# Transformer layers with attention, pooling, convolution, memory and gated feed-forward blocks

A Trainium2 kernel in Tile, and a series of changes to it. Each change is traced through the code, then its result is given.

The kernel keeps 512 tokens as four 128-row fp32 tiles in `self.x` and runs mixer, memory and feed-forward phases over them. Each phase reads `hT`, a normalised and transposed copy of the tokens held as a high and a low part, and `mm3` forms each product from three matmuls that accumulate in PSUM. `ending` adds a phase's output to `self.x` tile by tile and queues the next phase's `prenorm` in `self.late`; `ready(t)` runs queued entries from the front until tile `t` is done. Tiles come from pools whose tags share a fixed number of slots, and semaphores are generated from the order in which the code reads and writes each tile. In the last layer that runs `ffn1`, `reorder` permutes the rows of `self.x` through DRAM, and `ffn1` permutes its activations to match.

## The inputs

The reference program's inputs, by name, type and shape:

~~~text
x: float32 [1, 512, 1024]
mem: float32 [1, 256, 1024]
positions: int32 [1, 512]
norm_mix_pre: float32 [2, 1024]
norm_mix_post: float32 [2, 1024]
w_in: float32 [2, 1024, 6912]
pool_w: float32 [2, 4, 96, 96]
pool_scale: float32 [2, 384]
conv_b_w: float32 [2, 3, 384]
w_branch_a: float32 [2, 384, 1024]
w_branch_b: float32 [2, 384, 1024]
w_branch_c: float32 [2, 256, 1024]
w_out: float32 [2, 1024, 1024]
norm_mem_pre: float32 [2, 1024]
norm_mem_post: float32 [2, 1024]
norm_memkv: float32 [2, 1024]
w_mq: float32 [2, 1024, 512]
w_mkv: float32 [2, 1024, 1024]
w_mo: float32 [2, 512, 1024]
norm_ffn_pre: float32 [2, 1024]
norm_ffn_post: float32 [2, 1024]
w_up: float32 [2, 1024, 5632]
conv_ffn_w: float32 [2, 3, 2816]
w_down: float32 [2, 2816, 1024]
c_2: float32 [1, 1024]
ctx_2: float32 [1, 256, 1024]
c_ctx_2: float32 [1024]
ada_w_2: float32 [2, 1024, 6144]
ada_b_2: float32 [2, 6144]
norm_g_2: float32 [2, 4, 1024]
ffn_w13_2: float32 [2, 1024, 5632]
ffn_w2_2: float32 [2, 2816, 1024]
ab_w_in_2: float32 [1, 1024, 2304]
ab_w_out_2: float32 [1, 1024, 1024]
ab_sink_2: float32 [1, 8]
diff_lambda_2: float32 [1, 4, 64]
diff_subln_g_2: float32 [1, 128]
mla_w_in_2: float32 [1, 1024, 672]
mla_q_norm_g_2: float32 [1, 384]
mla_kv_norm_g_2: float32 [1, 256]
mla_wq_b_2: float32 [1, 384, 1536]
mla_wkv_b_2: float32 [1, 256, 2048]
mla_w_out_2: float32 [1, 1024, 1024]
~~~

## The kernel

This version passes the check below. Parts that the changes do not touch are left out, as marked.

~~~python
import math
from contextlib import ExitStack
import numpy as np
import concourse.bass as bass
import concourse.tile as tile
from concourse import mybir
from concourse.masks import make_identity
from concourse._compat import with_exitstack
F32 = mybir.dt.float32
R = mybir.dt.float32r
BF = mybir.dt.bfloat16
I32 = mybir.dt.int32
AF = mybir.ActivationFunctionType
ALU = mybir.AluOpType
AX = mybir.AxisListType
PSUM = bass.MemoryType.PSUM
P = 128
S = 512
D = 1024
KC = D // P
DEPTH = 2
NF = 22
EPS = 1e-6
FAR = 1e30
NT = S // P
def f32(ap):
    return ap.bitcast(F32)
class Fill:
    def __init__(self):
        self.gens, self.owed = [], 0.0
    def add(self, key, gen):
        self.gens.append((key, gen))
# ... lines 33 to 38 left out
    def run(self, ns):
        self.owed += ns
        while self.gens and self.owed > 0:
            self.owed -= self._one()
    def need(self, key):
        while any(k == key for k, _ in self.gens):
            self._one()
        self.owed = min(self.owed, 0.0)
    def drain(self):
        while self.gens:
            self._one()
def drain(gen):
    for _ in gen:
        pass
class Net:
    def __init__(self, tc, ctx, I, out):
# ... lines 55 to 58 left out
        self.ident = self.const.tile([P, P], F32, name="ident")
        make_identity(nc, self.ident)
        self.identb = self.const.tile([P, P], BF, name="identb")
        nc.vector.tensor_copy(self.identb, self.ident)
        self.mhalf = self.const.tile([P, 1], F32, name="mhalf")
        nc.vector.memset(self.mhalf, -0.5)
    def pool(self, ctx, name, bufs=1, **kw):
        return ctx.enter_context(self.tc.tile_pool(name=name, bufs=bufs, reuse_waits="tile", **kw))
    def psum_pools(self, ctx, **bufs):
        pool = self.pool(ctx, "psum", space=PSUM)
        self.banks = {tag: (pool, n) for tag, n in bufs.items()}
    def open_ring(self):
        self.ringctx = ExitStack()
        self.psum_pools(self.ringctx, ps=4)
    def psum(self, tag="ps"):
        pool, n = self.banks[tag]
        return pool.tile([P, 2, 512] if tag in ("ps", "S") else [P, 512], F32, name=tag, bufs=n)
    def copy(self, out, in_, scale=1.0):
        return self.nc.scalar.activation(out, in_, AF.Copy, scale=scale)
    def sub(self, out, a, b):
        return self.nc.vector.tensor_tensor(out, a, b, op=ALU.subtract)
    def split(self, hi, lo, src):
        self.copy(hi, src)
        self.sub(lo, src, f32(hi))
    def split_scaled(self, hi, lo, src, s):
        self.copy(hi, src, scale=s)
        self.nc.vector.scalar_tensor_tensor(lo, src, s, f32(hi), op0=ALU.mult, op1=ALU.subtract)
    def wload(self, src, pool=None):
        n = src.shape[1]
        pool = pool or self.wp
        raw = self.rawp.tile([P, 1024], F32, name="raw")
        hi = pool.tile([P, 1024], R, name="whi")
        lo = pool.tile([P, 1024], R, name="wlo")
        self.nc.sync.dma_start(raw[:, :n], src)
        self.split(hi[:, :n], lo[:, :n], raw[:, :n])
        return hi, lo
    def mm3(self, ps, l, r, first, last):
        mm = self.nc.tensor.matmul
        mm(ps, lhsT=l[0], rhs=r[0], start=first, stop=False)
        mm(ps, lhsT=l[0], rhs=r[1], start=False, stop=False)
        mm(ps, lhsT=l[1], rhs=r[0], start=False, stop=last)
    def gain(self, row):
        g = self.gp.tile([P, D], F32, name="g")
        self.nc.sync.dma_start(g, row.partition_broadcast(P))
        return g
    def rstd(self, src, n=D, junk=None):
        nc = self.nc
        s = "" if junk is None else "x"
        if junk is None:
            junk = self.jk.tile([P, D], BF, name="junk")
        ms = self.sm.tile([P, 1], F32, name="ms" + s)
        nc.scalar.activation(junk[:, :n], src, AF.Square, scale=n ** -0.5, accum_out=ms)
        r = self.sm.tile([P, 1], F32, name="rstd" + s)
        nc.gpsimd.tensor_scalar(r, ms, 1.0, EPS, op0=ALU.mult, op1=ALU.add)
        nc.gpsimd.tensor_tensor(r, r, self.mhalf, op=ALU.pow)
        return r
# ... lines 115 to 127 left out
    def prenorm(self, x, g, hT, t, shift=None, quick=False):
        h = self.big.tile([P, D], F32, name="big")
# ... lines 130 to 134 left out
    def postnorm(self, x, y, g, psum=False, last=False):
        stt = self.nc.vector.scalar_tensor_tensor
        r = self.rstd(y)
        yg = self.yg.tile([P, D], F32, name="yg")
        if psum and not last:
            stt(yg, y, r, g, op0=ALU.mult, op1=ALU.mult)
            self.nc.gpsimd.tensor_tensor(x, x, yg, op=ALU.add)
            return
        (self.nc.vector if last else self.nc.gpsimd).tensor_tensor(yg, y, g, op=ALU.mult)
        stt(x, yg, r, x, op0=ALU.mult, op1=ALU.add)
    def new_hT(self):
        return (self.hp.tile([P, KC, S], R, name="hThi"), self.hp.tile([P, KC, S], R, name="hTlo"))
    def new_hC(self):
        return (self.hcp.tile([P, KC, 256], R, name="hChi"), self.hcp.tile([P, KC, 256], R, name="hClo"))
    def lead1(self, name, l):
        g = self.gain(self.I[name][l])
        hT = self.new_hT()
        return hT, lambda t: self.prenorm(self.x[t], g, hT, t)
# ... lines 153 to 162 left out
    def ending(self, post, pre, lag=1):
        def epi(t, y):
            if len(self.late) > lag:
                self.late.pop(0)[1]()
            post(t, y)
            if pre:
                self.late.append((t, lambda: pre(t)))
        return epi
    def ready(self, t):
        while any(u == t for u, _ in self.late):
            self.late.pop(0)[1]()
    def projT(self, ps, unit, hT, kcs, col=0, n=S, w=P, off=0, first=True, last=True):
        for i, kc in enumerate(kcs):
            c = off + i * col
            self.mm3(ps, (unit[0][:, c : c + w], unit[1][:, c : c + w]), (hT[0][:, kc, :n], hT[1][:, kc, :n]),
                     first and i == 0, last and i == len(kcs) - 1)
    def out_part(self, acts, wsrc, tiles, yps, first, last, epi):
        units = [self.wload(w) for w in wsrc]
        def part(t, y):
            if first:
                yps[t] = self.yp.tile([P, D], F32, name="y")
# ... lines 184 to 188 left out
        self.out_tiles(acts, units, tiles, part)
    def out_tiles(self, acts, units, tiles, epi):
        for t in tiles:
            ps = self.psum()
            for i, (a, u) in enumerate(zip(acts, units)):
                for hf in range(2):
                    c = slice(hf * 512, hf * 512 + 512)
                    self.mm3(ps[:, hf], self.at(a, t), (u[0][:, c], u[1][:, c]), i == 0, i == len(acts) - 1)
            epi(t, ps.rearrange("p a b -> p (a b)"))
    def open_x(self, src=None):
        self.xctx = ExitStack()
        pool = self.pool(self.xctx, "x", side="right")
        self.x = [pool.tile([P, D], F32, name=f"x{t}") for t in range(4)]
# ... lines 202 to 210 left out
    def open_xc(self):
        self.xcctx = ExitStack()
        pool = self.pool(self.xcctx, "xc", side="right")
        self.xc = [pool.tile([P, D], F32, name=f"xc{t}") for t in range(2)]
        for t in range(2):
            self.nc.sync.dma_start(self.xc[t], self.I["ctx_2"][t * P : (t + 1) * P])
    def rope1(self):
        nc, I = self.nc, self.I
        c = self.c1
        self.cos2 = c.tile([P, 4, 16], F32, name="cos2")
        self.sin2 = c.tile([P, 4, 16], F32, name="sin2")
        with self.tc.tile_pool(name="ropetmp", bufs=1) as tp:
            pi = tp.tile([P, 4], I32, name="pi")
            nc.sync.dma_start(pi, I["positions"].rearrange("o (p b) -> (o p) b", b=4))
            pf = tp.tile([P, 4], F32, name="pf")
            nc.vector.tensor_copy(pf, pi)
            inv = tp.tile([P, 8], F32, name="inv")
            nc.sync.dma_start(inv, I["inv_freq"].partition_broadcast(P))
            r = tp.tile([P, 4, 8], F32, name="r")
# ... lines 230 to 236 left out
            n = tp.tile([P, 4, 8], F32, name="n")
# ... lines 238 to 245 left out
            a = tp.tile([P, 4, 8], F32, name="a")
# ... lines 247 to 252 left out
    def consts1(self):
        nc, I, c = self.nc, self.I, self.c1
        self.mask0 = c.tile([P, 7 * P], BF, name="mask0")
        self.mask12 = c.tile([P, 2 * P], BF, name="mask12")
        with self.tc.tile_pool(name="masktmp", bufs=1) as tp:
            m = tp.tile([P, 9 * P], F32, name="m")
# ... lines 259 to 261 left out
        self.poolc = c.tile([P, 3, 2, 17], F32, name="poolc")
        nc.sync.dma_start(self.poolc, I["poolc"])
    def tok_proj(self, hT, wsrc, tiles, n, evac, nk=KC, tags=("p",)):
        ws = [self.wload(wsrc[u]) for u in range((nk + 1) // 2)]
        tiles, todo = list(tiles), None
        for i, t in enumerate(tiles):
            self.ready(t)
            tag = tags[i % len(tags)]
            ps = (self.psum()[:, 0] if tag == "ps" else self.psum(tag))[:, :n]
            hi, lo = self.at(hT, t)
            for kc in range(nk):
                w, k = ws[kc // 2], kc % 2
                self.mm3(ps, (hi[:, kc], lo[:, kc]),
                         (w[0][:, k * n : k * n + n], w[1][:, k * n : k * n + n]), kc == 0, kc == nk - 1)
                if kc == nk // 2 and t != tiles[-1]:
                    self.ready(tiles[i + 1])
                yield 1.27 * n
            if todo:
                todo()
            r = evac(t, ps)
            todo = r if callable(r) else None
        if todo:
            todo()
    def pipeline(self, items, fill, ns):
        for i in range(len(items) + 3):
            for d in (0, 2, 1, 3):
                if 0 <= i - d < len(items) and items[i - d][d] is not None:
                    items[i - d][d]()
            fill.run(ns)
    def ptile(self):
        self.turn = (self.turn + 1) % 3
        return self.yg.tile([P, D], F32, name="yg") if self.turn == 2 else self.big.tile([P, D], F32, name="big")
    def nmax(self, sv, sink=None):
        nm = self.sm.tile([P, 1], F32, name="nm")
# ... lines 296 to 299 left out
    def exps(self, sv, nm, n, sink=None):
        nc = self.nc
        Pt = self.ptile()[:, :n]
        den = self.sm.tile([P, 1], F32, name="den")
        nc.scalar.activation(Pt, sv, AF.Exp, bias=nm, scale=-1.0, accum_out=den)
        if sink is not None:
            es = self.sm.tile([P, 1], F32, name="es")
# ... lines 307 to 310 left out
    def norm_probs(self, Pt, r):
        self.nc.gpsimd.tensor_scalar(Pt, Pt, r, 1.0, op0=ALU.mult, op1=ALU.mult)
    def probs_T(self, Pt, nk):
        nc = self.nc
        PT = self.ptp.tile([P, 6, P], F32, name="PT")[:, :nk]
# ... lines 316 to 332 left out
    def proj1(self, l, p, hT, g, tags):
        nc, W = self.nc, self.I["w_qkv"]
        tt = nc.vector.tensor_tensor
        for w, name in enumerate("qk"):
            tok = self.work.tile([P, 4, 384], F32, name="tok")
            yield from self.tok_proj(hT, W[l, p, w], range(4), 384, lambda t, ps: self.copy(tok[:, t], ps), tags=tags)
            U = tok.rearrange("p b (h d) -> p b h d", d=64)
            A = self.work.tile([P, 4, 6, 16], F32, name="ropeA")
            B = self.work.tile([P, 4, 6, 16], F32, name="ropeB")
# ... lines 342 to 348 left out
            g[name + "0"] = t0 = self.qk.tile([P, 2, 512], R, name="qk")
            g[name + "12"] = t12 = self.qk.tile([P, 2, 512], F32, name="qk")
# ... lines 351 to 359 left out
        g["v"] = vt = self.work.tile([P, 4, 384], F32, name="vt", bufs=2)
        yield from self.tok_proj(hT, W[l, p, 2], range(4), 384, lambda t, ps: self.copy(vt[:, t], ps), tags=tags)
    def items1(self, p, g, fill, oT):
# ... lines 363 to 365 left out
        def item(b, h):
# ... lines 367 to 382 left out
            def soft():
                st["P"], r = self.exps(st["s"], st["nm"], 768)
                self.norm_probs(st["P"], r)
            def tr():
                sh[b, h] = self.probs_T(st["P"], 6)
            def pv():
# ... lines 389 to 391 left out
                def vs(hh, k):
                    c = hh * 64 + (max(k - 3, 0)) * P
                    return v[:, k if k < 4 else b, c : c + 64]
                self.pv_pair(sh["o"][:, qs], [sh[b, 0], sh[b, 1]], vs)
                if b == 3:
                    self.copy(oT, sh["o"])
            return (qk, soft, tr, pv if h else None)
        return [item(b, h) for b in range(4) for h in range(2)]
    def shifts(self, dst, src, k):
        if k in (1, 2):
            return [(dst[:, k:4, :], src[:, 0 : 4 - k, :]), (dst[:, 0:k, 1:], src[:, 4 - k : 4, : P - 1])]
        j = k // 4
        return [(dst[:, :, j:], src[:, :, : P - j])]
    def heads(self, u, k):
        return u[:, 0:k, 0:1] if k in (1, 2) else u[:, :, 0 : k // 4]
    def conv3(self, c, u, w):
        nc = self.nc
        nc.scalar.activation(c, u, AF.Identity, scale=w[:, 2:3])
        for k in (1, 2):
            for d, s in self.shifts(c, u, k):
                nc.vector.scalar_tensor_tensor(d, s, w[:, 2 - k : 3 - k], d, op0=ALU.mult, op1=ALU.add)
    def conv_branch(self, l, hT, bT):
        nc, I = self.nc, self.I
        cw = self.work.tile([P, 3, 3], F32, name="cw")
        nc.sync.dma_start(cw, I["conv_b_w"][l])
        four = lambda ap: ap.rearrange("p (b j) -> p b j", b=4)
        cv = {}
        for c, i in ((0, 0), (0, 1), (1, 0), (1, 1), (0, 2), (2, 0), (2, 1), (1, 2), (2, 2)):
            ps = self.psum("p")
            yield from self.projT_steps(ps, self.wload(I["w_conv"][l, 3 * c + i]), hT)
            if i < 2:
                t = self.t2.tile([P, 512], F32, name="t2")
            if i == 0:
                self.copy(t, ps)
                u = t
            elif i == 1:
                nc.vector.tensor_tensor(u, u, ps, op=ALU.mult)
                self.conv3(four(t), four(u), cw[:, c])
                cv[c] = t
            else:
                nc.vector.tensor_tensor(bT[c], cv[c], ps, op=ALU.mult)
    def pool_in(self, l, hT, pooled):
        nc, I = self.nc, self.I
        for c in range(3):
            ps = self.psum("p")
            yield from self.projT_steps(ps, self.wload(I["w_pool"][l, c]), hT)
            new = lambda: self.t2.tile([P, 4, P], F32, name="t2")
            u = new()
            self.copy(u, ps.rearrange("p (b j) -> p b j", b=4))
            cur, keep = u, []
            for i, k in enumerate((1, 2, 4, 8)[: c + 2]):
                nxt = new()
                nc.gpsimd.tensor_copy(self.heads(nxt, k), self.heads(cur, k))
                for (d, s), (d0, _) in zip(self.shifts(nxt, cur, k), self.shifts(cur, cur, k)):
                    nc.gpsimd.tensor_tensor(d, d0, s, op=ALU.add)
                cur = nxt
                keep.append(nxt)
            t = new()
            pc = self.poolc[:, c]
            for i, s in enumerate(keep[-2:]):
                nc.vector.tensor_tensor(s[:, :, 0:4], s[:, :, 0:4], pc[:, i, 1:17].rearrange("p (b j) -> p b j", b=4), op=ALU.mult)
            nc.vector.scalar_tensor_tensor(t, keep[-2], pc[:, 0, 0:1], u, op0=ALU.mult, op1=ALU.subtract)
            nc.vector.scalar_tensor_tensor(t, keep[-1], pc[:, 1, 0:1], t, op0=ALU.mult, op1=ALU.add)
            tt = self.qk.tile([P, 2, 512], R, name="qk")
            self.split(tt[:, 0], tt[:, 1], t.rearrange("p b j -> p (b j)"))
            pooled.append(tt)
    def pool_out(self, l, pooled, aT):
        nc, I = self.nc, self.I
        pscale = self.work.tile([P, 3], F32, name="pscale")
        nc.sync.dma_start(pscale, I["pool_scale"][l])
        wpool = self.wload(I["pool_w"][l])
        blocks = (((0, 0), (1, 1)), ((0, 2), (1, 3), (2, 4)), ((1, 5), (2, 6)))
        for c in range(3):
            ps = self.psum("p")
            for i, (kc, u) in enumerate(blocks[c]):
                s = slice(u * P, (u + 1) * P)
                self.mm3(ps, (wpool[0][:, s], wpool[1][:, s]), (pooled[kc][:, 0], pooled[kc][:, 1]), i == 0, i == len(blocks[c]) - 1)
                yield 648
            nc.scalar.activation(aT[c], ps, AF.Identity, scale=pscale[:, c : c + 1])
    def projT_steps(self, ps, unit, hT):
        for kc in range(KC):
            c = slice(kc * P, (kc + 1) * P)
            self.mm3(ps, (unit[0][:, c], unit[1][:, c]), (hT[0][:, kc], hT[1][:, kc]), kc == 0, kc == KC - 1)
            yield 648
    def mix1(self, l, hT, lead):
        nc, I = self.nc, self.I
        with ExitStack() as ctx:
            cf = ExitStack()
            with ExitStack() as c2:
# ... lines 481 to 500 left out
                oF, aF, bF = ([fp.tile([P, 512], F32, name="brf") for _ in range(n)] for n in (2, 3, 3))
# ... lines 502 to 509 left out
            with ExitStack() as c2:
                self.t2 = self.pool(c2, "t2", 4)
                bp = self.pool(c2, "br", 8)
                def parts(F):
                    t = bp.tile([P, 2, 512], R, name="br")
# ... lines 515 to 520 left out
                for d in range(KC):
                    w = self.wload(I["w_abc"][l, d])
                    m = None
                    for br in range(3):
                        ps = self.psum()
                        self.projT(ps[:, 0], self.wload(I["w_gate"][l, br * KC + d]), hT, range(KC), col=P)
                        th = self.t2.tile([P, 512], F32, name="t2")
# ... lines 528 to 532 left out
                        n = self.t2.tile([P, 512], F32, name="t2")
# ... lines 534 to 537 left out
                    t = mp.tile([P, 2, 512], R, name="mT")
# ... lines 539 to 546 left out
    def mem_tiles(self, l):
# ... lines 548 to 550 left out
        self.mT = (mp.tile([P, KC, 256], R, name="mThi"), mp.tile([P, KC, 256], R, name="mTlo"))
        for t in range(2):
            m = self.yg.tile([P, D], F32, name="yg")
            self.nc.sync.dma_start(m, self.I["mem"][t * P : (t + 1) * P])
            self.prenorm(m, g, self.mT, t)
    def out_full(self, ctx, acts, W, tiles, epi):
        wo = self.pool(ctx, "wo", 3)
        Wo = W.rearrange("(k p) d -> k p d", p=P)
        self.out_tiles(acts, [self.wload(Wo[k], wo if k > 4 else None) for k in range(KC)], tiles, epi)
    def mem1(self, l, hT, lead):
        nc, I = self.nc, self.I
        with ExitStack() as ctx:
            mk = self.pool(ctx, "memkv")
            kT = mk.tile([P, 4, 2, 256], R, name="kT")
            V = (mk.tile([P, 2, 512], R, name="Vhi"), mk.tile([P, 2, 512], R, name="Vlo"))
# ... lines 566 to 573 left out
            for u in range(4):
                w = self.wload(I["w_mv"][l, u])
                for k in range(2):
                    kc = 2 * u + k
                    for t in range(2):
                        hi, lo = self.at(mT, t)
                        self.mm3(ps[:, t], (hi[:, kc], lo[:, kc]), (w[0][:, k * 512 : k * 512 + 512], w[1][:, k * 512 : k * 512 + 512]),
                                 kc == 0, kc == KC - 1)
            self.ready(3)
            self.split(V[0], V[1], ps)
            self.mctx.close()
            mp = self.pool(ctx, "PT")
            pp = self.pool(ctx, "P", 2)
            units = [self.wload(I["w_mq"][l, h]) for h in range(4)]
            qT = [u4.tile([P, 2, 512], R, name="u4") for _ in range(4)]
            oT = [u4.tile([P, 2, 512], R, name="u4") for _ in range(4)]
            def queries(half):
                cs = slice(half * 256, half * 256 + 256)
                for h in range(0, 4, 2):
                    ps = self.psum()
                    for i in range(2):
                        self.projT(ps[:, i, :256], units[h + i], (hT[0][:, :, cs], hT[1][:, :, cs]), range(KC), col=P, n=256)
                        self.split_scaled(qT[h + i][:, 0, cs], qT[h + i][:, 1, cs], ps[:, i, :256], -(128 ** -0.5))
            def attend(half):
                Ps = []
                for t in (2 * half, 2 * half + 1):
                    q = slice(t * P, (t + 1) * P)
                    ps = self.psum()
                    sv = ps.rearrange("p a (b k) -> p (a b) k", b=2)
                    for h in range(4):
                        self.mm3(sv[:, h], (qT[h][:, 0, q], qT[h][:, 1, q]), (kT[:, h, 0], kT[:, h, 1]), True, True)
                    Pt = pp.tile([P, 4, 256], F32, name="P")
                    self.softmax(Pt, sv, 4)
                    Ps.append(Pt)
                return Ps
            def transposes(Ps):
                PT = (mp.tile([P, 8, 256], R, name="PThi"), mp.tile([P, 8, 256], R, name="PTlo"))
                for i, Pt in enumerate(Ps):
                    pt = self.psum()
                    for k in range(8):
                        nc.tensor.transpose(pt[:, k // 4, (k % 4) * P : (k % 4 + 1) * P], Pt[:, k // 2, (k % 2) * P : (k % 2 + 1) * P], self.ident)
                    qh = slice(i * P, (i + 1) * P)
                    self.split(PT[0][:, :, qh], PT[1][:, :, qh], pt.rearrange("p a (k q) -> p (a k) q", q=P))
                return PT
            def values(half, PT):
                cs = slice(half * 256, half * 256 + 256)
                for h in range(0, 4, 2):
                    ps = self.psum()
                    for i in range(2):
                        v = slice((h + i) * P, (h + i + 1) * P)
                        for k in range(2):
                            self.mm3(ps[:, i, :256], (V[0][:, k, v], V[1][:, k, v]), (PT[0][:, 2 * (h + i) + k], PT[1][:, 2 * (h + i) + k]), k == 0, k == 1)
                        self.split(oT[h + i][:, 0, cs], oT[h + i][:, 1, cs], ps[:, i, :256])
            queries(0)
            Ps = attend(0)
            queries(1)
            PT = transposes(Ps)
            Ps = attend(1)
            values(0, PT)
            g = self.gain(I["norm_mem_post"][l])
            hT, pre = lead()
            Wo = I["w_mo"][l].rearrange("(k p) d -> k p d", p=P)
            units = [self.wload(Wo[k]) for k in range(4)]
            acts = [(o[:, 0], o[:, 1]) for o in oT]
            epi = self.ending(lambda t, y: self.postnorm(self.x[t], y, g, psum=True, last=t == 3), pre)
            self.out_tiles(acts, units, (0,), epi)
            PT = transposes(Ps)
            self.out_tiles(acts, units, (1,), epi)
            values(1, PT)
            self.out_tiles(acts, units, (2, 3), epi)
        return hT
    def softmax(self, Pt, sv, group, nsink=None):
        nc = self.nc
        nm = self.sm.tile([P, 4], F32, name="nm4")[:, :group]
        nc.vector.tensor_reduce(nm, sv, axis=AX.X, op=ALU.min)
        if nsink is not None:
            nc.vector.tensor_tensor(nm, nm, nsink, op=ALU.min)
        den = self.sm.tile([P, 4], F32, name="den4")[:, :group]
        for h in range(group):
            nc.scalar.activation(Pt[:, h], sv[:, h], AF.Exp, bias=nm[:, h : h + 1], scale=-1.0, accum_out=den[:, h : h + 1])
        if nsink is not None:
            es = self.sm.tile([P, 4], F32, name="es4")[:, :group]
            nc.vector.tensor_tensor(es, nm, nsink, op=ALU.subtract)
            nc.scalar.activation(es, es, AF.Exp)
            nc.vector.tensor_tensor(den, den, es, op=ALU.add)
        nc.vector.reciprocal(den, den)
        for h in range(group):
            self.norm_probs(Pt[:, h], den[:, h : h + 1])
    def up_lead(self, load, pss, hT):
        self.ready(1)
        for half in range(2):
            cs = slice(half * 256, half * 256 + 256)
            for f in range(2):
                for i in range(2):
                    self.projT(pss[f][:, i, cs], load[f][i], (hT[0][:, :, cs], hT[1][:, :, cs]), range(KC), col=P, n=256)
                    if f + i:
                        self.ready(1 + f + i)
    def ffn1(self, l, hT, lead):
        nc, I = self.nc, self.I
        last_layer = l == DEPTH - 1
        with ExitStack() as ctx:
            cp = self.pool(ctx, "cw")
            self.t2 = self.pool(ctx, "t2", 5)
            actp = self.pool(ctx, "act", 6)
            ap = self.pool(ctx, "ada")
            self.yp = self.pool(ctx, "y", 4)
            cw = cp.tile([P, NF, 3], F32, name="cw")
            nc.sync.dma_start(cw, I["conv_ffn_w"][l])
            g = self.gain(I["norm_ffn_post"][l])
            yps = {}
            Wd = I["w_down"][l].rearrange("(k p) d -> k p d", p=P)
            xs = self.x
            fill = Fill()
            fill.add("ada", self.ada_rows(l, ap))
            f0 = 0
            early = {}
            for n in (4, 4, 4, 3, 3, 4):
                acts = []
                for f in range(f0, f0 + n):
                    if f == 0:
                        load = [[self.wload(I["w_up"][l, i * NF + k]) for i in range(2)] for k in range(2)]
                        early = {k: self.psum() for k in range(2)}
                        self.up_lead(load, early, hT)
                        if last_layer:
                            self.reorder()
                    if f in early:
                        ps = early[f]
                    else:
                        ps = self.psum()
                        for i in range(2):
                            self.projT(ps[:, i], self.wload(I["w_up"][l, i * NF + f]), hT, range(KC), col=P)
                    c = self.t2.tile([P, 4, P], F32, name="t2")
                    self.conv3(c, ps[:, 0].rearrange("p (b j) -> p b j", b=4), cw[:, f])
                    cf = c.rearrange("p b j -> p (b j)")
                    nc.scalar.activation(cf, cf, AF.Silu)
                    a = self.t2.tile([P, 512], F32, name="t2")
                    nc.vector.tensor_tensor(a, cf, ps[:, 1], op=ALU.mult)
                    t = actp.tile([P, 2, 512], R, name="act")
                    if last_layer:
                        av = a.rearrange("p (b t j) -> p b t j", b=4, t=4)
                        hi, lo = (t[:, i].rearrange("p (t b j) -> p b t j", b=4, t=4) for i in range(2))
                        self.copy(hi, av)
                        self.sub(lo, av, f32(hi))
                    else:
                        self.split(t[:, 0], t[:, 1], a)
                    acts.append((t[:, 0], t[:, 1]))
                    if f > 1:
                        fill.run(3)
                epi = None
                if f0 + n == NF:
                    fill.drain()
                    hT, pre = lead()
                    epi = self.ending(lambda t, y: self.postnorm(xs[t], y, g, last=t == 3), pre)
                self.out_part(acts, [Wd[f] for f in range(f0, f0 + n)], range(4), yps, f0 == 0, f0 + n == NF, epi)
                f0 += n
        return hT
    def reorder(self):
        nc = self.nc
        d = self.dram.tile([S, D], F32, name="xd")
        for b in range(4):
            nc.sync.dma_start(d[b * P : (b + 1) * P], self.x[b])
        for t in range(4):
            for b in range(4):
                nc.sync.dma_start(self.x[t][32 * b : 32 * b + 32], d[b * P + 32 * t : b * P + 32 * t + 32])
    def ada_setup(self):
        nc, I = self.nc, self.I
        raw = self.const.tile([P, KC, 2], F32, name="craw")
        nc.sync.dma_start(raw[:, :, 0], I["c_2"].rearrange("o (k p) -> p (o k)", p=P))
        nc.sync.dma_start(raw[:, :, 1], I["c_ctx_2"].rearrange("(k p) -> p k", p=P))
        self.cs = self.const.tile([P, KC, 2], F32, name="cs")
        nc.scalar.activation(self.cs, raw, AF.Silu)
        self.ones = self.const.tile([P, 32], F32, name="ones")
        nc.gpsimd.memset(self.ones, 1.0)
        self.ada = [self.dram.tile([2, 6, D], F32, name=f"ada{l}") for l in range(DEPTH)]
    def ada_rows(self, l, pool):
        nc, I = self.nc, self.I
        for i in range(6):
            acc = [pool.tile([P, D], F32, name=f"acc{r}") for r in range(2)]
            for kc in range(KC):
                w = pool.tile([P, D], F32, name="adaw", bufs=2)
                nc.sync.dma_start(w, I["ada_w_2"][l][kc * P : (kc + 1) * P, i * D : (i + 1) * D])
                c = [self.cs[:, kc, r : r + 1] for r in range(2)]
                if kc == 0:
                    nc.vector.tensor_scalar(acc[0], w, c[0], 1.0, op0=ALU.mult, op1=ALU.mult)
                    nc.gpsimd.tensor_scalar(acc[1], w, c[1], 1.0, op0=ALU.mult, op1=ALU.mult)
                else:
                    nc.vector.scalar_tensor_tensor(acc[0], w, c[0], acc[0], op0=ALU.mult, op1=ALU.add)
                    p = pool.tile([P, D], F32, name="adap")
                    nc.gpsimd.tensor_scalar(p, w, c[1], 1.0, op0=ALU.mult, op1=ALU.mult)
                    nc.gpsimd.tensor_tensor(acc[1], acc[1], p, op=ALU.add)
                yield 1
            bias = pool.tile([P, 512], F32, name="adab")
            gi = (None, 0, 1, None, 2, 3)[i]
            if gi is not None:
                ng = pool.tile([P, 512], F32, name="adag")
            ps = self.psum()[:, 0]
            for q in range(4):
                r, h = q // 2, q % 2
                rows, cols = slice(32 * q, 32 * q + 32), slice(h * 512, h * 512 + 512)
                nc.sync.dma_start(bias[rows], I["ada_b_2"][l, i * D + h * 512 : i * D + h * 512 + 512].partition_broadcast(32))
                if gi is not None:
                    nc.sync.dma_start(ng[rows], I["norm_g_2"][l, gi, cols].partition_broadcast(32))
                nc.tensor.matmul(ps[rows], lhsT=self.ones, rhs=acc[r][:, cols], start=True, stop=True, tile_position=(0, 32 * q))
            nc.vector.tensor_tensor(bias, bias, ps, op=ALU.add)
            if gi is not None:
                nc.vector.scalar_tensor_tensor(bias, bias, 1.0 if i in (1, 4) else 0.0, ng, op0=ALU.add, op1=ALU.mult)
            for q in range(4):
                r, h = q // 2, q % 2
                nc.sync.dma_start(self.ada[l][r : r + 1, i, h * 512 : h * 512 + 512], bias[32 * q : 32 * q + 1])
            yield 1
    def mod_row(self, l, row, i, pool=None):
        t = (pool or self.gp).tile([P, D], F32, name="g")
        self.nc.sync.dma_start(t, self.ada[l][row, i].partition_broadcast(P))
        return t
    def consts2(self, c):
        nc, I = self.nc, self.I
        self.mask2 = c.tile([P, 2 * P], BF, name="mask2")
        with self.tc.tile_pool(name="masktmp", bufs=1) as tp:
            m = tp.tile([P, 2 * P], F32, name="m")
            nc.sync.dma_start(m, I["mask2"])
            nc.vector.tensor_copy(self.mask2, m)
            lv = tp.tile([P, 2, 2, 64], F32, name="lv")
            nc.sync.dma_start(lv, I["diff_lambda_2"].rearrange("e r d -> (e r d)").partition_broadcast(P))
            pr = tp.tile([P, 2, 64], F32, name="pr")
            nc.vector.tensor_tensor(pr, lv[:, :, 0], lv[:, :, 1], op=ALU.mult)
            e2 = tp.tile([P, 2], F32, name="e2")
            nc.vector.reduce_sum(e2, pr, axis=AX.X)
            nc.scalar.activation(e2, e2, AF.Exp)
            self.nlam = c.tile([P, 1], F32, name="nlam")
# ... lines 803 to 805 left out
        self.sink = c.tile([P, 8], F32, name="sink")
        nc.sync.dma_start(self.sink, I["ab_sink_2"].rearrange("e h -> (e h)").partition_broadcast(P))
        self.nsink = c.tile([P, 8], F32, name="nsink")
        nc.vector.tensor_scalar(self.nsink, self.sink, -1.0, None, op0=ALU.mult)
        self.subln = c.tile([P, P], F32, name="subln")
        nc.sync.dma_start(self.subln, I["diff_subln_g_2"].rearrange("e d -> (e d)").partition_broadcast(P))
        nc.vector.tensor_scalar(self.subln, self.subln, 1.0 - lam_init, None, op0=ALU.mult)
    def tables(self, pool, names, w):
        self.tabs = {}
        for n in names:
            self.tabs[n] = pool.tile([P, 4, w], F32, name=n)
            self.nc.sync.dma_start(self.tabs[n], self.I[n])
    def rope2(self, U, cos, sin, nh, dim):
        nc = self.nc
        q = dim // 4
        A = self.work.tile([P, nh, dim], F32, name="ropeA")
        B = self.work.tile([P, nh, dim], F32, name="ropeB")
        cb = cos.unsqueeze(1).to_broadcast([P, nh, dim])
        nc.vector.tensor_tensor(A, U, cb, op=ALU.mult)
        Uv = U.rearrange("p h (a s q) -> p h a s q", a=2, s=2)
        Bv = B.rearrange("p h (a s q) -> p h a s q", a=2, s=2)
        sv = sin.rearrange("p (a s q) -> p a s q", a=2, s=2)
        for s in range(2):
            nc.vector.tensor_tensor(Bv[:, :, :, s], Uv[:, :, :, 1 - s], sv[:, :, s].unsqueeze(1).to_broadcast([P, nh, 2, q]), op=ALU.mult)
        nc.vector.tensor_tensor(U, A, B, op=ALU.add)
    def transposed(self, tok, col, tiles, dst, scale, w=P, tag="p"):
        tiles = list(tiles)
        for i in range(0, len(tiles), 4):
# ... lines 834 to 841 left out
    def proj_ab(self, hT, i, g, tags, tiles=(0, 1, 2, 3, 4, 5)):
        tok = self.work.tile([P, 6, 256], F32, name="tok")
        v = self.work.tile([P, 6, P], F32, name="v", bufs=3)
        def evac(t, ps):
            self.copy(tok[:, t], ps[:, 0:256])
            self.nc.vector.tensor_copy(v[:, t], ps[:, 256:384])
            if t < 4:
                for u, nh in ((tok, 4), (v, 2))[: 2 if i == 4 else 1]:
                    self.rope2(u[:, t].rearrange("p (h d) -> p h d", d=64), self.tabs["cos_ab"][:, t], self.tabs["sin_ab"][:, t], nh, 64)
# ... lines 851 to 853 left out
        for n, src, col, s in lst:
            g[n] = self.qk.tile([P, 2, 768], R, name="qk")
# ... lines 856 to 858 left out
    def diff_items(self, h, g, fill, oB):
# ... lines 860 to 867 left out
        def finish(t, nk):
            v = g["v"]
            PT = sh["T", t]
# ... lines 871 to 875 left out
        def item(t, m, first):
# ... lines 877 to 889 left out
            def soft():
                sh.setdefault(t, []).append(self.exps(st["s"], st["nm"], 768))
                if m:
                    combine(t)
            def tr():
                sh["T", t] = self.probs_T(sh[t][0][0], 6)
            return (qk, soft, tr if m else None, (lambda: finish(t, 6)) if m else None)
        def ctx_item(t):
            st = {}
            q = slice(t * P, (t + 1) * P)
            def qk():
                qT, kT = g["a"], g["b"]
                ps = self.psum("S")
                st["nm"] = nm = self.sm.tile([P, 2], F32, name="nm2")
# ... lines 904 to 908 left out
            def soft():
                sh[t] = [self.exps(st["s"][:, m, :256], st["nm"][:, m : m + 1], 256) for m in range(2)]
                combine(t)
            def tr():
                sh["T", t] = self.probs_T(sh[t][0][0], 2)
            return (qk, soft, tr, lambda: finish(t, 2))
        return [item(t, m, t == 0 and m == 0) for t in range(4) for m in range(2)] + [ctx_item(t) for t in (4, 5)]
    def window_items(self, g4, g5, fill, oT):
# ... lines 917 to 920 left out
        def item(t, c, kv):
# ... lines 922 to 945 left out
            def soft():
                st["P"], r = self.exps(st["s"], st["nm"], nk * P, sink)
                self.norm_probs(st["P"], r)
            def tr():
                sh[t, c, kv] = self.probs_T(st["P"], nk)
            def pv():
# ... lines 952 to 961 left out
            return (qk, soft, tr, pv if kv else None)
        def ctx_item(t, half, kv):
            st = {}
            rows = slice(64 * kv, 64 * kv + 64)
# ... lines 966 to 973 left out
            def soft():
                st["P"] = self.ptile()[:, :512]
                i = 4 * kv + 2 * half
                self.softmax(st["P"].rearrange("p (c k) -> p c k", c=2), st["s"], 2, nsink=self.nsink[:, i : i + 2])
            def tr():
                sh[t, half, kv] = self.probs_T(st["P"], 4).rearrange("p (c k) q -> p k c q", k=2)
            def pv():
# ... lines 981 to 990 left out
    def mix_ab(self, hT, lead):
        nc, I = self.nc, self.I
        with ExitStack() as ctx:
            with ExitStack() as c2:
# ... lines 995 to 1016 left out
                oB = [oBp.tile([P, 6, P], F32, name=f"oB{h}") for h in range(4)]
# ... lines 1018 to 1046 left out
    def ffn2(self, l, hT, xs, parts, nact, lead):
# ... lines 1048 to 1050 left out
        with ExitStack() as ctx:
# ... lines 1052 to 1057 left out
            W = I["ffn_w13_2"]
# ... lines 1059 to 1061 left out
            for n in parts:
                acts = []
                for f in range(f0, f0 + n):
# ... lines 1065 to 1084 left out
                    s = sp.tile([P, nt * P], F32, name="s")
# ... lines 1086 to 1090 left out
                    a = ap.tile([P, 2, nt * P], R, name="a")
                    self.split(a[:, 0], a[:, 1], s)
                    acts.append((a[:, 0], a[:, 1]))
                epi = None
                if f0 + n == NF:
                    gc = self.mod_row(l, 1, 5) if nt > 4 else None
                    gx = self.mod_row(l, 0, 5)
                    hT, pre = lead() if lead else (None, None)
                    epi = self.ending(lambda t, y: self.postnorm(xs[t], y, gx if t < 4 else gc, last=t == 3), pre, 2 if nt > 4 else 1)
                self.out_part(acts, [Wd[f] for f in range(f0, f0 + n)], tiles, yps, f0 == 0, f0 + n == NF, epi)
                f0 += n
        return hT
    def mla_latents(self, hT, lat, kTs):
        nc, I = self.nc, self.I
        work = self.work
        gq = work.tile([P, 384], F32, name="gq")
        nc.sync.dma_start(gq, I["mla_q_norm_g_2"].rearrange("e d -> (e d)").partition_broadcast(P))
        gk = work.tile([P, 256], F32, name="gk")
        nc.sync.dma_start(gk, I["mla_kv_norm_g_2"].rearrange("e d -> (e d)").partition_broadcast(P))
        qlT = (lat.tile([P, 3, 512], R, name="qlhi"), lat.tile([P, 3, 512], R, name="qllo"))
        klT = (lat.tile([P, 2, 768], R, name="klhi"), lat.tile([P, 2, 768], R, name="kllo"))
        krs = work.tile([P, 6, 96], F32, name="krs")
        nc.gpsimd.memset(krs, 0.0)
        def norm_T(src, n, g, dst, t):
            r = self.rstd(src, n)
            tok = work.tile([P, 384], F32, name="lat", bufs=2)[:, :n]
            nc.vector.scalar_tensor_tensor(tok, src, r, g, op0=ALU.mult, op1=ALU.mult)
            def tr():
                ps = self.psum()[:, 0]
                for c in range(n // P):
                    nc.tensor.transpose(ps[:, c * P : (c + 1) * P], tok[:, c * P : (c + 1) * P], self.ident)
                q = slice(t * P, (t + 1) * P)
                self.split(dst[0][:, :, q], dst[1][:, :, q], ps[:, :n].rearrange("p (c q) -> p c q", c=n // P))
            return tr
        def kv_evac(t, ps):
            nc.vector.tensor_copy(krs[:, t, 64:96], ps[:, 256:288])
            if t < 4:
                self.rope2(krs[:, t : t + 1, 64:96], self.tabs["cos_c"][:, t], self.tabs["sin_c"][:, t], 1, 32)
            return norm_T(ps[:, :256], 256, gk, klT, t)
        drain(self.tok_proj(hT, I["mla_w_kv_2"], (4, 5, 0, 1, 2, 3), 288, kv_evac, tags=("ps",)))
        drain(self.tok_proj(hT, I["mla_w_q_2"], range(4), 384, lambda t, ps: norm_T(ps, 384, gq, qlT, t), tags=("ps",)))
        ps = self.psum().rearrange("p a b -> p (a b)")
        for t in range(6):
            nc.tensor.transpose(ps[:96, t * P : (t + 1) * P], krs[:, t], self.ident)
        for j in range(2):
            self.split(kTs[j][0][64:96, 0], kTs[j][1][64:96, 0], ps[64:96, :768])
            for i in range(2):
                nc.gpsimd.tensor_scalar(kTs[j][i][64:96, 1], f32(kTs[j][i][64:96, 0]), 1.0, 1.0, op0=ALU.mult, op1=ALU.mult)
        return qlT, klT
    def proj_mla(self, grp, pr, qlT, klT, kT, g, tags):
        nc, I = self.nc, self.I
        if pr == 0:
            tok = g["tok"] = self.work.tile([P, 4, 384], F32, name="tok")
            def evac(t, ps):
                self.copy(tok[:, t], ps)
                self.rope2(tok[:, t].rearrange("p (h d) -> p h d", d=96)[:, :, 64:96], self.tabs["cos_c"][:, t], self.tabs["sin_c"][:, t], 4, 32)
            yield from self.tok_proj(qlT, [I["mla_wq_b_2"][grp, :, :768], I["mla_wq_b_2"][grp, :, 768:]], range(4), 384, evac, nk=3, tags=tags)
            w = g["w"] = self.wload(I["mla_wkv_b_2"][grp])
            v = g["v"] = self.work.tile([P, 6, 256], F32, name="v", bufs=2)
            for t in range(6):
                ps = self.psum(tags[t % len(tags)])[:, :256]
                q = slice(t * P, (t + 1) * P)
                for kc in range(2):
                    c = slice(512 + 256 * kc, 768 + 256 * kc)
                    self.mm3(ps, (klT[0][:, kc, q], klT[1][:, kc, q]), (w[0][:, c], w[1][:, c]), kc == 0, kc == 1)
                    yield 327
                self.copy(v[:, t], ps)
# ... lines 1158 to 1167 left out
        qT2 = self.hcp.tile([P, KC, 256], R, name=("hChi", "hClo")[pr]).rearrange("p (h a b) n -> p h a (b n)", h=2, a=2)
# ... lines 1169 to 1172 left out
    def mla_items(self, grp, pr, kT, g, fill, after, oT):
        sh = {}
        def item(t, h):
# ... lines 1176 to 1189 left out
            def soft():
                st["P"], r = self.exps(st["s"], st["nm"], 768)
                self.norm_probs(st["P"], r)
            def tr():
                sh[t, h] = self.probs_T(st["P"], 6)
            def pv():
# ... lines 1196 to 1204 left out
    def mix_mla(self, hT, lead):
        nc, I = self.nc, self.I
        with ExitStack() as ctx:
            with ExitStack() as c2:
# ... lines 1209 to 1211 left out
                kTs = [(lat.tile([P, 2, 768], R, name=f"kThi{i}"), lat.tile([P, 2, 768], R, name=f"kTlo{i}")) for i in range(2)]
# ... lines 1213 to 1236 left out
    def run(self, ctx, stop=None):
# ... lines 1238 to 1245 left out
        self.dram = ctx.enter_context(tc.tile_pool(name="dram", bufs=1, space=bass.MemoryType.DRAM))
        self.xd = self.dram.tile([S, D], F32, name="xd")
# ... lines 1248 to 1297 left out
def _units(W, n):
    K, N = W.shape
    return W.reshape(K // P, P, N // n, n).transpose(2, 1, 0, 3).reshape(N // n, P, K // P * n)
def _pairs(W):
    K, N = W.shape
    return W.reshape(K // 256, 2, P, N).transpose(0, 2, 1, 3).reshape(K // 256, P, 2 * N)
def layout(inp):
    st = lambda f: np.stack([f(l) for l in range(DEPTH)])
    A = {}
# ... lines 1307 to 1397 left out
def build(nc, arrays, stop=None):
    I = {k: nc.dram_tensor(f"in_{k}_dram", a.shape, mybir.dt.from_np(a.dtype), kind="ExternalInput").ap() for k, a in arrays.items()}
    out = nc.dram_tensor("out_0_dram", (S, D), F32, kind="ExternalOutput").ap()
# ... lines 1401 to 1411 left out
~~~

## The check

Each version is built for the chip and then run in the instruction-level simulator with its race detector on. The run must end, and the outputs must be finite and agree with the reference within bounds. A version can fail by a data race (a PSUM bank conflict among them), a semaphore race, a deadlock, NaN or inf, wrong values, a read of memory that it has not written, or a refusal by the build. The simulator fills memory that was never written with NaN and refuses most reads of bytes that still belong to an earlier tile. Tile gives a tile its slot at its first write; tiles of one tag take their slots in the order in which the code first writes them, while other ready work may be reordered; a deadlock over slots is found when the kernel is built.

## Change 1, to the kernel above

~~~diff
--- before.py
+++ after.py
@@ -402,8 +402,6 @@
             return [(dst[:, k:4, :], src[:, 0 : 4 - k, :]), (dst[:, 0:k, 1:], src[:, 4 - k : 4, : P - 1])]
         j = k // 4
         return [(dst[:, :, j:], src[:, :, : P - j])]
-    def heads(self, u, k):
-        return u[:, 0:k, 0:1] if k in (1, 2) else u[:, :, 0 : k // 4]
     def conv3(self, c, u, w):
         nc = self.nc
         nc.scalar.activation(c, u, AF.Identity, scale=w[:, 2:3])
@@ -415,21 +413,22 @@
         cw = self.work.tile([P, 3, 3], F32, name="cw")
         nc.sync.dma_start(cw, I["conv_b_w"][l])
         four = lambda ap: ap.rearrange("p (b j) -> p b j", b=4)
-        cv = {}
-        for c, i in ((0, 0), (0, 1), (1, 0), (1, 1), (0, 2), (2, 0), (2, 1), (1, 2), (2, 2)):
-            ps = self.psum("p")
-            yield from self.projT_steps(ps, self.wload(I["w_conv"][l, 3 * c + i]), hT)
-            if i < 2:
-                t = self.t2.tile([P, 512], F32, name="t2")
-            if i == 0:
-                self.copy(t, ps)
-                u = t
-            elif i == 1:
-                nc.vector.tensor_tensor(u, u, ps, op=ALU.mult)
-                self.conv3(four(t), four(u), cw[:, c])
-                cv[c] = t
-            else:
-                nc.vector.tensor_tensor(bT[c], cv[c], ps, op=ALU.mult)
+        for c in range(3):
+            ts = []
+            for i in range(3):
+                ps = self.psum("p")
+                yield from self.projT_steps(ps, self.wload(I["w_conv"][l, 3 * c + i]), hT)
+                if i < 2:
+                    t = self.t2.tile([P, 512], F32, name="t2")
+                if i == 0:
+                    self.copy(t, ps)
+                    u = t
+                elif i == 1:
+                    nc.vector.tensor_tensor(u, u, ps, op=ALU.mult)
+                    self.conv3(four(t), four(u), cw[:, c])
+                    cv = t
+                else:
+                    nc.vector.tensor_tensor(bT[c], cv, ps, op=ALU.mult)
     def pool_in(self, l, hT, pooled):
         nc, I = self.nc, self.I
         for c in range(3):
@@ -441,7 +440,7 @@
             cur, keep = u, []
             for i, k in enumerate((1, 2, 4, 8)[: c + 2]):
                 nxt = new()
-                nc.gpsimd.tensor_copy(self.heads(nxt, k), self.heads(cur, k))
+                nc.gpsimd.tensor_copy(nxt, cur)
                 for (d, s), (d0, _) in zip(self.shifts(nxt, cur, k), self.shifts(cur, cur, k)):
                     nc.gpsimd.tensor_tensor(d, d0, s, op=ALU.add)
                 cur = nxt
~~~

The change removes `heads`, makes `pool_in` copy all of `cur` into `nxt` before the shifted adds, and walks `conv_branch` one channel chunk at a time with a single `cv`. Two things are to be checked: whether each `t2` tile, `cv` included, keeps its slot until its last reader in the new order, and whether the adds on `nxt` land after the full copy and leave the same sums.

`conv_branch` takes two `t2` tiles per chunk: `u`, filled by `self.copy(t, ps)`, and the result of `conv3`, which `cv` names. `u` is last read inside `conv3`, and `cv` by `nc.vector.tensor_tensor(bT[c], cv, ps, op=ALU.mult)`. Both readers are issued before the next chunk first writes a `t2` tile, so a wait for either slot looks only backward. The old tuple ran `(1, 1)` before `(0, 2)` and held three such tiles together; this order holds two. `3 * c + i` still picks the same weights, so each tile keeps its slot and its value.

`nc.gpsimd.tensor_copy(nxt, cur)` writes 512 elements per partition, and the adds then write the `shifts` ranges of the same tile, an overlap that is tracked. Both run on GPSIMD, where a core works through its own 16 partitions instruction by instruction (the Trainium skill, GPSIMD Engine Reference). Each add takes `d0` and `s` from `cur`, so copied values under `d` are never operands. The uncovered heads keep `cur`, and the sums are the same.

Verdict: it passes the check.

Result: the version passed the check.

## Change 2, to the kernel above

~~~diff
--- before.py
+++ after.py
@@ -664,10 +664,9 @@
         for half in range(2):
             cs = slice(half * 256, half * 256 + 256)
             for f in range(2):
+                self.ready(2 * half + f)
                 for i in range(2):
                     self.projT(pss[f][:, i, cs], load[f][i], (hT[0][:, :, cs], hT[1][:, :, cs]), range(KC), col=P, n=256)
-                    if f + i:
-                        self.ready(1 + f + i)
     def ffn1(self, l, hT, lead):
         nc, I = self.nc, self.I
         last_layer = l == DEPTH - 1
@@ -683,6 +682,8 @@
             yps = {}
             Wd = I["w_down"][l].rearrange("(k p) d -> k p d", p=P)
             xs = self.x
+            if last_layer:
+                self.reorder()
             fill = Fill()
             fill.add("ada", self.ada_rows(l, ap))
             f0 = 0
~~~

The change makes `up_lead` call `self.ready(2 * half + f)` before each pair of projections and adds, for the last layer, a `reorder()` at the start of `ffn1`. Two things are to be checked: whether both token tiles in each 256-column half of `hT` are written before `projT` reads them, and whether every `prenorm` held in `self.late` reads `self.x` before `reorder()` overwrites it.

`mem1` ends with `out_tiles` over `(0,)`, `(1,)` and `(2, 3)`, and its `ending` uses `lag=1`. Tile 2's `epi` pops tile 0's `prenorm` and tile 3's pops tile 1's, so `ffn1` starts with tiles 2 and 3 in `self.late`. In half 0, `ready(0)` and `ready(1)` find nothing to run, and columns 0 to 255 are complete. In half 1 with `f = 0`, `ready(2)` writes columns 256 to 383. Both `projT` calls then read `cs = slice(256, 512)`, and `ready(3)` comes only with `f = 1`.

The first matmul of `mm3` takes `r[0]`, the `hThi` tile. Its columns 384 to 511 have no earlier write, so those bytes still belong to an earlier `hThi` tile and the read is refused. A chip would multiply stale tokens.

There is a second fault: in the last layer `reorder()` now permutes `self.x` before the pending `prenorm` of tiles 2 and 3. It needs `l == DEPTH - 1`, while layer 0 already makes the bad read.

Verdict: it reads memory that it has not written, or goes out of bounds.

Result: the version read memory that it had not written, or went out of bounds.

~~~text
RuntimeError: Attempt to read data for sbuf tensor hThi_4474 (id: 568) accessed memory that's potentially conflicting with
  - hThi_3476 (line 146, 
~~~

## Change 3, to the kernel above

~~~diff
--- before.py
+++ after.py
@@ -1115,18 +1115,16 @@
             r = self.rstd(src, n)
             tok = work.tile([P, 384], F32, name="lat", bufs=2)[:, :n]
             nc.vector.scalar_tensor_tensor(tok, src, r, g, op0=ALU.mult, op1=ALU.mult)
-            def tr():
-                ps = self.psum()[:, 0]
-                for c in range(n // P):
-                    nc.tensor.transpose(ps[:, c * P : (c + 1) * P], tok[:, c * P : (c + 1) * P], self.ident)
-                q = slice(t * P, (t + 1) * P)
-                self.split(dst[0][:, :, q], dst[1][:, :, q], ps[:, :n].rearrange("p (c q) -> p c q", c=n // P))
-            return tr
+            ps = self.psum()[:, 0]
+            for c in range(n // P):
+                nc.tensor.transpose(ps[:, c * P : (c + 1) * P], tok[:, c * P : (c + 1) * P], self.ident)
+            q = slice(t * P, (t + 1) * P)
+            self.split(dst[0][:, :, q], dst[1][:, :, q], ps[:, :n].rearrange("p (c q) -> p c q", c=n // P))
         def kv_evac(t, ps):
             nc.vector.tensor_copy(krs[:, t, 64:96], ps[:, 256:288])
             if t < 4:
                 self.rope2(krs[:, t : t + 1, 64:96], self.tabs["cos_c"][:, t], self.tabs["sin_c"][:, t], 1, 32)
-            return norm_T(ps[:, :256], 256, gk, klT, t)
+            norm_T(ps[:, :256], 256, gk, klT, t)
         drain(self.tok_proj(hT, I["mla_w_kv_2"], (4, 5, 0, 1, 2, 3), 288, kv_evac, tags=("ps",)))
         drain(self.tok_proj(hT, I["mla_w_q_2"], range(4), 384, lambda t, ps: norm_T(ps, 384, gq, qlT, t), tags=("ps",)))
         ps = self.psum().rearrange("p a b -> p (a b)")
~~~

The change makes `norm_T` issue its transposes and `split` at once instead of returning `tr` for `tok_proj` to call one tile later. Two things are to be checked: whether `tok_proj` still runs correctly when `evac` returns `None`, and whether the four-slot `ps` ring and two-slot `lat` ring serve the projection and transpose tiles in their new order without a cyclic wait.

`tok_proj` keeps `r = evac(t, ps)` and `todo = r if callable(r) else None`. `norm_T` and `kv_evac` now return `None`, so `todo` stays `None` and both `if todo:` tests skip. The transposes and `split` have been issued inside `evac` by then. Six calls fill the 768 columns of `klT` and four fill the 512 of `qlT` before `drain` returns, so nothing is lost.

`open_ring` gives `ps=4`, each slot two of PSUM's eight 2 KiB banks. Per token tile the order is now projection, then transposes. The projection's readers are the copy to `krs` (in `kv_evac` alone), the `Square` in `rstd` and the `scalar_tensor_tensor`, all issued before the transposes take their slot. The transposes' readers are the two instructions of `split`, issued before the next projection. At `self.ready(tiles[i + 1])` only the current projection still lacks issued readers. A `lat` tile is last read by its own transposes, so the third one waits on instructions already issued. Every slot wait points backward, and no circle can form.

Verdict: it passes the check.

Result: the version passed the check.

## Change 4, on top of change 1

~~~diff
--- before.py
+++ after.py
@@ -402,6 +402,8 @@
             return [(dst[:, k:4, :], src[:, 0 : 4 - k, :]), (dst[:, 0:k, 1:], src[:, 4 - k : 4, : P - 1])]
         j = k // 4
         return [(dst[:, :, j:], src[:, :, : P - j])]
+    def heads(self, u, k):
+        return u[:, 0:k, 0:1] if k in (1, 2) else u[:, :, 0 : k // 4]
     def conv3(self, c, u, w):
         nc = self.nc
         nc.scalar.activation(c, u, AF.Identity, scale=w[:, 2:3])
@@ -440,7 +442,7 @@
             cur, keep = u, []
             for i, k in enumerate((1, 2, 4, 8)[: c + 2]):
                 nxt = new()
-                nc.gpsimd.tensor_copy(nxt, cur)
+                nc.gpsimd.tensor_copy(self.heads(nxt, k), self.heads(cur, k))
                 for (d, s), (d0, _) in zip(self.shifts(nxt, cur, k), self.shifts(cur, cur, k)):
                     nc.gpsimd.tensor_tensor(d, d0, s, op=ALU.add)
                 cur = nxt
~~~

The change restores `heads` and makes `pool_in` copy only that slice of `cur` into `nxt` before the shifted adds. Two things are to be checked: whether the slice from `heads` and the destinations from `shifts` together cover every element of `nxt` for each `k`, and whether each add takes its unshifted operand from `cur` rather than from uncopied bytes of `nxt`.

Each tile holds 4 blocks of 128, or 512 elements per partition. For `k` of 1 or 2, `heads` gives `u[:, 0:k, 0:1]`, which is `k` elements. `shifts` gives blocks `k` to 3 whole and positions 1 to 127 of blocks 0 to `k - 1`: 384 + 127 for `k = 1`, 256 + 254 for `k = 2`. The totals are 1 + 511 and 2 + 510. For `k = 4`, `j` is 1 and the parts are 4 + 508; for `k = 8`, `j` is 2 and they are 8 + 504. Every case reaches 512 without overlap, so all of `nxt` is written before it becomes `cur` or is read from `keep`.

The loop zips `self.shifts(nxt, cur, k)` with `self.shifts(cur, cur, k)`. From the first pair come `d` in `nxt` and `s` in `cur`; from the second comes `d0`, the range of `d` taken in `cur`. `nc.gpsimd.tensor_tensor(d, d0, s, op=ALU.add)` therefore reads only `cur`. That tile is complete, because `u` is copied whole from `ps` and each later `cur` is a finished `nxt`. No uncopied byte is an operand.

Verdict: it passes the check.

Result: the version passed the check.

## Change 5, to the kernel above

~~~diff
--- before.py
+++ after.py
@@ -666,8 +666,7 @@
             for f in range(2):
                 for i in range(2):
                     self.projT(pss[f][:, i, cs], load[f][i], (hT[0][:, :, cs], hT[1][:, :, cs]), range(KC), col=P, n=256)
-                    if f + i:
-                        self.ready(1 + f + i)
+                self.ready(2 + f)
     def ffn1(self, l, hT, lead):
         nc, I = self.nc, self.I
         last_layer = l == DEPTH - 1
@@ -683,6 +682,8 @@
             yps = {}
             Wd = I["w_down"][l].rearrange("(k p) d -> k p d", p=P)
             xs = self.x
+            if last_layer:
+                self.reorder()
             fill = Fill()
             fill.add("ada", self.ada_rows(l, ap))
             f0 = 0
~~~

The change calls `self.ready(2 + f)` once after each pair of projections in `up_lead` and adds, for the last layer, a `reorder()` ahead of the unit loop in `ffn1`. Two things are to be checked: whether tiles 2 and 3 of `hT` are written before the second half's `projT` reads them, and whether every `prenorm` pending in `self.late` reads `self.x` before `reorder()` overwrites it.

`mem1` ends through `ending` with `lag=1`: tile 2's `epi` pops tile 0's `prenorm` and tile 3's pops tile 1's. Tiles 2 and 3 stay in `self.late`. In half 0, `self.ready(2 + f)` runs tile 2's after the `f = 0` pair and tile 3's after the `f = 1` pair. Half 1 comes later, so its `projT` calls read columns 256 to 511 already written, and this place holds.

With `l == DEPTH - 1`, `reorder()` is now issued while both entries are pending. It stores the four tiles to `d` and reloads each `self.x[t]` from rows `32 * t` to `32 * t + 31` of every old tile. The pending calls evaluate `self.x[t]` when they run, so they normalise the new tiles 2 and 3. Their `hT` columns hold rows 64 to 127 of all four old tiles, and rows 0 to 63 of old tiles 2 and 3 appear nowhere.

The activations are still permuted from the old order by `"p (b t j) -> p b t j"`. Every access is ordered and finite, but the `reorder()` after `up_lead` is still there and puts `self.x` back in the old order, so `ffn1` adds permuted feed-forward output to tiles in the old order.

Verdict: it gives wrong values.

Result: the version gave wrong values.

~~~text
output 0 (1, 512, 1024): relative error 1.183e+00 (under 2e-2 is asked for); farthest at (0, 390, 691): 11.041884422302246 for -12.758424758911133
~~~
